# An extra Silu activation on the Scalar engine at the start of the S5 scan phase

A Trainium2 kernel in raw Bass, reviewed for correctness before it was run.

## The reference

~~~python
import math
import jax, jax.numpy as jnp
from jax import lax
import numpy as np
D_MODEL = 2048
BATCH = 1
SEQ = 256
DEPTH = 2
CHUNK = 64
N_MIXERS = 2
N_GDN_LAYERS = (DEPTH + 1) // 2
N_S5_LAYERS = DEPTH // 2
GDN_K_HEADS = 16
GDN_V_HEADS = 32
GDN_HEAD_K = 128
GDN_HEAD_V = 128
GDN_CONV = 4
GDN_KEY_DIM = GDN_K_HEADS * GDN_HEAD_K
GDN_VAL_DIM = GDN_V_HEADS * GDN_HEAD_V
GDN_CONV_DIM = 2 * GDN_KEY_DIM + GDN_VAL_DIM
GDN_PROJ_DIM = GDN_CONV_DIM + GDN_VAL_DIM + 2 * GDN_V_HEADS
S5_GROUP_CH = 16
S5_GROUPS = D_MODEL // S5_GROUP_CH
S5_STATE = 64
FF_DIM = 4 * D_MODEL
PLE_DIM = 256
NORM_EPS = 1e-6
L2_EPS = 1e-6
kernel_name = 'hybrid_gdn_s5_stream_encoder'
def rms_norm(x, g):
    xf = x.astype(jnp.float32)
    y = xf * lax.rsqrt(jnp.mean(xf * xf, axis=-1, keepdims=True) + NORM_EPS)
    return (y * g.astype(jnp.float32)).astype(x.dtype)
def l2_normalize(x):
    xf = x.astype(jnp.float32)
    return xf * lax.rsqrt(jnp.sum(xf * xf, axis=-1, keepdims=True) + L2_EPS)
def causal_depthwise_conv(x, w):
    k, c = w.shape
    return lax.conv_general_dilated(
        x, w[:, None, :].astype(x.dtype), window_strides=(1,), padding=[(k - 1, 0)],
        dimension_numbers=('NWC', 'WIO', 'NWC'), feature_group_count=c)
def gated_delta_rule_chunked(q, k, v, g, beta):
    bsz, seq, nh, dk = q.shape
    dv = v.shape[-1]
    nc = seq // CHUNK
    def to_chunks(t):
        return t.reshape(bsz, nc, CHUNK, nh, -1).transpose(0, 3, 1, 2, 4)
    q, k, v = to_chunks(q), to_chunks(k), to_chunks(v)
    g = to_chunks(g[..., None])[..., 0]
    beta = to_chunks(beta[..., None])[..., 0]
    gc = jnp.cumsum(g, axis=-1)
    idx = jnp.arange(CHUNK)
    causal = idx[:, None] >= idx[None, :]
    strict = idx[:, None] > idx[None, :]
    decay = jnp.where(causal, jnp.exp(jnp.minimum(gc[..., :, None] - gc[..., None, :], 0.0)), 0.0)
    kb = k * beta[..., None]
    m = jnp.where(strict, jnp.einsum('bhnid,bhnjd->bhnij', kb, k) * decay, 0.0)
    eye = jnp.eye(CHUNK, dtype=m.dtype)
    t_inv = lax.linalg.triangular_solve(eye + m, jnp.broadcast_to(eye, m.shape),
                                        left_side=True, lower=True, unit_diagonal=True)
    u = jnp.einsum('bhnij,bhnjd->bhnid', t_inv, v * beta[..., None])
    w = jnp.einsum('bhnij,bhnjd->bhnid', t_inv, kb * jnp.exp(gc)[..., None])
    qk = jnp.where(causal, jnp.einsum('bhnid,bhnjd->bhnij', q, k) * decay, 0.0)
    g_last = gc[..., -1]
    qg = q * jnp.exp(gc)[..., None]
    kd = k * jnp.exp(g_last[..., None] - gc)[..., None]
    def step(state, xs):
        qg_n, kd_n, w_n, u_n, qk_n, gl_n = xs
        v_new = u_n - jnp.einsum('bhck,bhkv->bhcv', w_n, state)
        o_n = (jnp.einsum('bhck,bhkv->bhcv', qg_n, state)
               + jnp.einsum('bhij,bhjv->bhiv', qk_n, v_new))
        state = state * jnp.exp(gl_n)[..., None, None] + jnp.einsum('bhck,bhcv->bhkv', kd_n, v_new)
        return state, o_n
    s0 = jnp.zeros((bsz, nh, dk, dv), jnp.float32)
    xs = tuple(jnp.moveaxis(t, 2, 0) for t in (qg, kd, w, u, qk, g_last))
    _, o = lax.scan(step, s0, xs)
    return o.transpose(1, 0, 3, 2, 4).reshape(bsz, seq, nh, dv)
def gdn_mixer(hn, w_in, conv_w, a_log, dt_bias, o_norm, w_out):
    bsz, seq, _ = hn.shape
    proj = hn @ w_in
    qkv = proj[..., :GDN_CONV_DIM]
    z = proj[..., GDN_CONV_DIM:GDN_CONV_DIM + GDN_VAL_DIM]
    b = proj[..., GDN_CONV_DIM + GDN_VAL_DIM:GDN_CONV_DIM + GDN_VAL_DIM + GDN_V_HEADS]
    a = proj[..., GDN_CONV_DIM + GDN_VAL_DIM + GDN_V_HEADS:]
    qkv = jax.nn.silu(causal_depthwise_conv(qkv, conv_w))
    q = qkv[..., :GDN_KEY_DIM].reshape(bsz, seq, GDN_K_HEADS, GDN_HEAD_K)
    k = qkv[..., GDN_KEY_DIM:2 * GDN_KEY_DIM].reshape(bsz, seq, GDN_K_HEADS, GDN_HEAD_K)
    v = qkv[..., 2 * GDN_KEY_DIM:].reshape(bsz, seq, GDN_V_HEADS, GDN_HEAD_V).astype(jnp.float32)
    rep = GDN_V_HEADS // GDN_K_HEADS
    q = jnp.repeat(l2_normalize(q), rep, axis=2) * (GDN_HEAD_K ** -0.5)
    k = jnp.repeat(l2_normalize(k), rep, axis=2)
    beta = jax.nn.sigmoid(b.astype(jnp.float32))
    g = -jnp.exp(a_log.astype(jnp.float32)) * jax.nn.softplus(a.astype(jnp.float32) + dt_bias.astype(jnp.float32))
    o = gated_delta_rule_chunked(q, k, v, g, beta)
    o = rms_norm(o, o_norm) * jax.nn.silu(z.reshape(bsz, seq, GDN_V_HEADS, GDN_HEAD_V).astype(jnp.float32))
    return o.reshape(bsz, seq, GDN_VAL_DIM).astype(hn.dtype) @ w_out
def s5_mixer(hn, w_in, lam_re, lam_im, log_step, b_re, b_im, c_re, c_im, d_skip, w_out):
    bsz, seq, _ = hn.shape
    u = (hn @ w_in).astype(jnp.float32)
    ug = u.reshape(bsz, seq, S5_GROUPS, S5_GROUP_CH).astype(jnp.complex64)
    lam = lax.complex(lam_re.astype(jnp.float32), lam_im.astype(jnp.float32))
    step = jnp.exp(log_step.astype(jnp.float32))[:, None]
    lam_bar = jnp.exp(lam * step)
    b_bar = lax.complex(b_re.astype(jnp.float32), b_im.astype(jnp.float32)) * ((lam_bar - 1.0) / lam)[..., None]
    bu = jnp.einsum('bsgc,gpc->bsgp', ug, b_bar)
    a = jnp.broadcast_to(lam_bar, bu.shape)
    def combine(left, right):
        a1, x1 = left
        a2, x2 = right
        return a1 * a2, a2 * x1 + x2
    _, states = lax.associative_scan(combine, (a, bu), axis=1)
    c = lax.complex(c_re.astype(jnp.float32), c_im.astype(jnp.float32))
    y = jnp.einsum('bsgp,gcp->bsgc', states, c).real.reshape(bsz, seq, D_MODEL)
    y = y + d_skip.astype(jnp.float32) * u
    h = jax.nn.gelu(y).astype(hn.dtype)
    vg = h @ w_out
    return vg[..., :D_MODEL] * jax.nn.sigmoid(vg[..., D_MODEL:])
def squared_relu_mlp(hn, w_up, w_down):
    return jnp.square(jax.nn.relu(hn @ w_up)) @ w_down
def setup_inputs(seed: int = 0) -> dict:
    key = jax.random.key(seed)
    ks = iter(jax.random.split(key, 40))
    def normal(shape, scale):
        return jax.random.normal(next(ks), shape, jnp.float32) * scale
    def gain(shape):
        return 1.0 + normal(shape, 0.02)
    x = normal((BATCH, SEQ, D_MODEL), 1.0)
    p = normal((DEPTH, BATCH, SEQ, PLE_DIM), 1.0)
    norm_mix = gain((DEPTH, D_MODEL))
    norm_mlp = gain((DEPTH, D_MODEL))
    norm_ple = gain((DEPTH, D_MODEL))
    norm_final = gain((D_MODEL,))
    gdn_w_in = normal((N_GDN_LAYERS, D_MODEL, GDN_PROJ_DIM), D_MODEL ** -0.5)
    gdn_conv_w = normal((N_GDN_LAYERS, GDN_CONV, GDN_CONV_DIM), GDN_CONV ** -0.5)
    gdn_a_log = jnp.log(jax.random.uniform(next(ks), (N_GDN_LAYERS, GDN_V_HEADS), jnp.float32, 1.0, 16.0))
    dt = jnp.exp(jax.random.uniform(next(ks), (N_GDN_LAYERS, GDN_V_HEADS), jnp.float32,
                                    math.log(1e-3), math.log(1e-1)))
    gdn_dt_bias = dt + jnp.log(-jnp.expm1(-dt))
    gdn_o_norm = gain((N_GDN_LAYERS, GDN_HEAD_V))
    gdn_w_out = normal((N_GDN_LAYERS, GDN_VAL_DIM, D_MODEL), GDN_VAL_DIM ** -0.5)
    s5_w_in = normal((N_S5_LAYERS, D_MODEL, D_MODEL), D_MODEL ** -0.5)
    n_idx = jnp.arange(S5_STATE, dtype=jnp.float32)
    s5_lam_re = -0.5 + normal((N_S5_LAYERS, S5_GROUPS, S5_STATE), 0.01)
    s5_lam_im = math.pi * n_idx + normal((N_S5_LAYERS, S5_GROUPS, S5_STATE), 0.01)
    s5_log_step = jax.random.uniform(next(ks), (N_S5_LAYERS, S5_GROUPS), jnp.float32,
                                     math.log(1e-3), math.log(1e-1))
    s5_b_re = normal((N_S5_LAYERS, S5_GROUPS, S5_STATE, S5_GROUP_CH), (2 * S5_GROUP_CH) ** -0.5)
    s5_b_im = normal((N_S5_LAYERS, S5_GROUPS, S5_STATE, S5_GROUP_CH), (2 * S5_GROUP_CH) ** -0.5)
    s5_c_re = normal((N_S5_LAYERS, S5_GROUPS, S5_GROUP_CH, S5_STATE), S5_STATE ** -0.5)
    s5_c_im = normal((N_S5_LAYERS, S5_GROUPS, S5_GROUP_CH, S5_STATE), S5_STATE ** -0.5)
    s5_d = normal((N_S5_LAYERS, D_MODEL), 1.0)
    s5_w_out = normal((N_S5_LAYERS, D_MODEL, 2 * D_MODEL), D_MODEL ** -0.5)
    mlp_w_up = normal((DEPTH, D_MODEL, FF_DIM), D_MODEL ** -0.5)
    mlp_w_down = normal((DEPTH, FF_DIM, D_MODEL), FF_DIM ** -0.5)
    ple_w_proj = normal((DEPTH, PLE_DIM, D_MODEL), PLE_DIM ** -0.5)
    ple_w_gate = normal((DEPTH, D_MODEL, D_MODEL), D_MODEL ** -0.5)
    return {'x': x, 'p': p, 'norm_mix': norm_mix, 'norm_mlp': norm_mlp, 'norm_ple': norm_ple,
            'norm_final': norm_final, 'gdn_w_in': gdn_w_in, 'gdn_conv_w': gdn_conv_w,
            'gdn_a_log': gdn_a_log, 'gdn_dt_bias': gdn_dt_bias, 'gdn_o_norm': gdn_o_norm,
            'gdn_w_out': gdn_w_out, 's5_w_in': s5_w_in, 's5_lam_re': s5_lam_re, 's5_lam_im': s5_lam_im,
            's5_log_step': s5_log_step, 's5_b_re': s5_b_re, 's5_b_im': s5_b_im, 's5_c_re': s5_c_re,
            's5_c_im': s5_c_im, 's5_d': s5_d, 's5_w_out': s5_w_out, 'mlp_w_up': mlp_w_up,
            'mlp_w_down': mlp_w_down, 'ple_w_proj': ple_w_proj, 'ple_w_gate': ple_w_gate}
def reference(x, p, norm_mix, norm_mlp, norm_ple, norm_final, gdn_w_in, gdn_conv_w, gdn_a_log,
              gdn_dt_bias, gdn_o_norm, gdn_w_out, s5_w_in, s5_lam_re, s5_lam_im, s5_log_step,
              s5_b_re, s5_b_im, s5_c_re, s5_c_im, s5_d, s5_w_out, mlp_w_up, mlp_w_down,
              ple_w_proj, ple_w_gate):
    h = x
    for i in range(DEPTH):
        j = i // N_MIXERS
        hn = rms_norm(h, norm_mix[i])
        if i % N_MIXERS == 0:
            mix = gdn_mixer(hn, gdn_w_in[j], gdn_conv_w[j], gdn_a_log[j], gdn_dt_bias[j],
                            gdn_o_norm[j], gdn_w_out[j])
        else:
            mix = s5_mixer(hn, s5_w_in[j], s5_lam_re[j], s5_lam_im[j], s5_log_step[j],
                           s5_b_re[j], s5_b_im[j], s5_c_re[j], s5_c_im[j], s5_d[j], s5_w_out[j])
        h = h + mix.astype(h.dtype)
        h = h + squared_relu_mlp(rms_norm(h, norm_mlp[i]), mlp_w_up[i], mlp_w_down[i]).astype(h.dtype)
        gate = jax.nn.sigmoid((rms_norm(h, norm_ple[i]) @ ple_w_gate[i]).astype(jnp.float32))
        h = h + (gate * (p[i] @ ple_w_proj[i]).astype(jnp.float32)).astype(h.dtype)
    return rms_norm(h, norm_final)
_drawn_inputs = setup_inputs
def setup_inputs(seed=0):
    import zlib
    import numpy as np
    out = dict(_drawn_inputs(seed))
    spreads = {}
    factors = {'norm_mix': 2.997,
     'norm_mlp': 2.721,
     'norm_ple': 64.0,
     'norm_final': 7.443,
     'gdn_o_norm': 4.522,
     's5_lam_re': 64.0,
     's5_lam_im': 25.416,
     's5_log_step': 29.608,
     's5_b_re': 35.664,
     's5_b_im': 35.736,
     's5_c_re': 35.952,
     's5_c_im': 34.84}
    for name, (base, spread) in spreads.items():
        noise = np.random.default_rng([zlib.crc32(name.encode()), seed]).standard_normal(out[name].shape)
        drawn = base * np.exp(spread * noise) if base else spread * noise
        out[name] = __import__('jax').numpy.asarray(drawn.astype(out[name].dtype))
    for name, factor in factors.items():
        out[name] = (out[name] * factor).astype(out[name].dtype)
    return out
~~~

## The kernel before

This version passed the check below.

Parts that the change does not touch are left out, as marked.

~~~python
import math
from contextlib import ExitStack
import concourse.bass as bass
from concourse import mybir
ALU = mybir.AluOpType
ACT = mybir.ActivationFunctionType
F32 = mybir.dt.float32
F32R = mybir.dt.float32r
def span(x, n):
    return slice(x, x + n) if isinstance(x, int) else bass.ds(x, n)
P = 128
NT = 256
D = 2048
KT = D // P
FF = 4 * D
KH = 16
QUARTERS = 4
QK = KT // QUARTERS
EPS = 1e-6
MAGIC = 12582912.0
C_ID, C_ONE, C_U, C_SAME, C_M16, C_L1, C_L2, C_HALF, C_T, C_PAR = 0, 128, 256, 384, 512, 640, 768, 896, 1152, 1408
C_EPS = 1414
V_MIX, V_MLP, V_PLE, V_FIN, V_D = 0, 32, 64, 96, 112
H_BETA, H_GC, H_BEXP, H_KD, H_G, H_BHALF, H_GLAST, H_COLS = 0, 4, 8, 12, 16, 20, 24, 32
GDN_CHUNKS = 6 * KH
N_PARAMS = 20
TWO_PI_EXACT = 2 * math.pi
TWO_PI = 6.283185
PI_BELOW = 3.1415925
TP1, TP2 = 6.28125, 2029 / 2 ** 20
TP3 = 2 * math.pi - TP1 - TP2
class Sems:
    def __init__(self, nc, ctx):
        self._nc, self._ctx, self._made = nc, ctx, {}
    def __call__(self, name):
        if name not in self._made:
            self._made[name] = self._ctx.enter_context(self._nc.semaphore(name))
        return self._made[name]
def trunk(nc, t, out):
    with ExitStack() as ctx:
        S = Sems(nc, ctx)
        def sb(name, shape, dt=F32, scope=ctx):
            return scope.enter_context(nc.sbuf_tensor(name, shape, dt))
        bank = [ctx.enter_context(nc.psum_tensor(f"bank{i}", [P, 512], F32)) for i in range(8)]
# ... lines 45 to 70 left out
        eps = sb("eps", [P, 1])
        tcol = sb("tcol", [P, 6])
        tq = sb("tq", [P, 2, 1])
        tiles_ = sb("tiles", [P, 6, NT])
# ... lines 75 to 108 left out
        T = [gs(f"T{i}", [P, 4, P]) for i in range(6)]
# ... lines 110 to 132 left out
        h_dram = nc.dram_tensor("h_scratch", (P, KT, NT), F32, kind="Internal").ap()
        turns_dram = nc.dram_tensor("turns_scratch", (KT, P, 4, NT), F32, kind="Internal").ap()
# ... lines 135 to 155 left out
        N_CHUNKS = n0
# ... lines 157 to 246 left out
        K_FINAL, H_FINAL = k, upd
# ... lines 248 to 668 left out
        def _(se):
# ... lines 670 to 691 left out
            A_(conv_w[:, :, :].rearrange("p a b -> p (a b)"), A[:, P:3 * P])
            link(A_(cf[:, 0:2, :].rearrange("p a b -> p (a b)"), A[:, 3 * P:4 * P]))
            A_(cf[:, 2, :], B[:, 0:64], ACT.Exp).then_inc(S("vectors_ready"), 2)
            for g in range(8):
                se.wait_ge(S("x_turned"), g + 1)
                se.wait_ge(S("x_squared"), 2)
                A_(h0[:, 2 * g:2 * g + 2, :].rearrange("p k n -> p (k n)"), (C, Dk, E, F)[g % 4][:, :]).then_inc(S("h0_ready"), 1)
            bh = mid[:, 0:2, :].rearrange("p a n -> p (a n)")
            A_(bh, ba_w[:, :]).then_inc(S("ba_hi"), 1)
            se.wait_ge(S("vectors_ready"), 2)
            for kt in range(KT):
                se.wait_ge(S("x_turned"), 8 + kt // 2 + 1)
                A_(act[:, kt, 0:NT], (C, Dk, E, F)[kt // 2 % 4][:, (kt % 2) * NT:(kt % 2 + 1) * NT],
                   scale=vec[:, V_MIX + kt:V_MIX + kt + 1]).then_inc(S("x_hi"), 1)
            se.wait_ge(S("setup_vectors"), 1)
            A_(cf[:, 5, :], cf[:, 4, :], ACT.Exp).then_inc(S("setup_functions"), 1)
            se.wait_ge(S("setup_vectors"), 2)
            A_(cf[:, 11, :], cf[:, 10, :], ACT.Sin)
            A_(cf[:, 12, :], cf[:, 10, :], ACT.Sin, scale=0.5).then_inc(S("setup_functions"), 1)
            se.wait_ge(S("setup_vectors"), 3)
            A_(cf[:, 13, :], cf[:, 13, :], ACT.Sin).then_inc(S("setup_functions"), 1)
            se.wait_ge(S("ba_done"), 1)
            v = A[:, 0:P].rearrange("p (b k h) -> p b k h", b=2, k=2)
            gv = lambda i: ga[:, i, :].rearrange("p (b h) -> p b h", b=2)
            A_(gv(0), v[:, :, 0, :], ACT.Exp, scale=-1.0).then_inc(S("setup_functions"), 1)
            A_(abias[:, 2, :], abias[:, 0, :], ACT.Exp).then_inc(S("setup_functions"), 1)
            se.wait_ge(S("setup_vectors"), 5)
            A_(ga[:, 5, :], ga[:, 4, :], ACT.Exp, scale=-1.0).then_inc(S("setup_functions"), 1)
            se.wait_ge(S("setup_vectors"), 6)
            A_(ga[:, 6, :], ga[:, 5, :], ACT.Ln).then_inc(S("setup_functions"), 1)
            se.wait_ge(S("gc_done"), 1)
            A_(ga[:, 9, :], B[:, 0:64], ACT.Exp)
            A_(ga[:, 1, :], B[:, 128:192], ACT.Exp)
            A_(ga[:, 3, :], B[:, 192:256], ACT.Exp).then_inc(S("setup_functions"), 1)
            se.wait_ge(S("setup_vectors"), 8)
            A_(ga[:, 11, :], ga[:, 11, :], ACT.Exp).then_inc(S("setup_functions"), 1)
            def gate_tanh(n, par, src, ready, v_ready, first=False):
                se.wait_ge(S(ready), v_ready)
                if not first:
                    se.wait_ge(S("gated"), n - 1)
                A_(tanh[:, par, :], src, ACT.Tanh, scale=0.5).then_inc(S("tanh_ready"), 1)
            def front(hd, j, first=False):
                n = 6 * hd + j
                half_copy(se, n + 1, n, j % 2, first=first)
                gate_tanh(n, j % 2, y[:, j, :], "conv_done", 4 * hd + j + 1, first)
            def front_z(r, j):
                n = 6 * r + 4 + j
                half_copy(se, n + 1, n, j)
                gate_tanh(n, j, z[:, j, :], "acc_freed", n + 1)
            for n in range(4):
                for q in range(QUARTERS):
                    split_hi(se, n + 1, q, (n + 1) % 3, (n + 1) // 3 + 1, reused=n + 1 >= 2, par=(n + 1) % 2)
                if n < 3:
                    front(0, n, first=n < 2)
            def squares(r):
                se.wait_ge(S("gated"), 6 * r + 2)
                A_(sq[:, :, :].rearrange("p m q -> p (m q)"), y[:, 0:2, :].rearrange("p a n -> p (a n)"),
                   ACT.Square).then_inc(S("sq_ready"), 1)
            def inverse_lengths(r):
                se.wait_ge(S("ssum"), r + 1)
                rn_ = rn[:, :, :].rearrange("p m q -> p (m q)")
                A_(rn_, Dk[:, :], ACT.Ln, scale=0.25, bias=eps[:, 0:1]).then_inc(S("lengths_read"), 1)
                se.wait_ge(S("lengths_read"), r + 1)
                A_(rn_, rn_, ACT.Exp, scale=-0.5).then_inc(S("qk_inverse"), 1)
            def core(r, s):
                w = lambda name, k=1, o=1: se.wait_ge(S(name), k * r + o)
                fl = lambda a: a[:, :, :].rearrange("p m q -> p (m q)")
                if s == 0:
                    w("gcrow")
                    A_(fl(erow), C[:, :], ACT.Exp).then_inc(S("erow_ready"), 1)
                elif s == 1:
                    w("d1_ready")
                    A_(fl(D1), fl(D1), ACT.Exp, scale=-1.0).then_inc(S("D1_ready"), 1)
                    w("d2_ready")
                    A_(fl(qkT), fl(qkT), ACT.Exp).then_inc(S("D2_ready"), 1)
                elif s == 3:
                    w("PT_turned")
                    A_(fl(PT), A[:, :]).then_inc(S("PT_ready"), 1)
                elif s == 4:
                    w("P2_done")
                    w("L_ready")
                    A_(fl(P2), C[:, :]).then_inc(S("P2_ready"), 1)
                    w("hs_ready")
                    w("vk_turned")
                    for m in range(4):
                        mm = A_(Vb[:, m, :], Dk[:, m * P:(m + 1) * P], scale=hs[:, H_BHALF + m:H_BHALF + m + 1])
                    mm.then_inc(S("Vb_ready"), 1)
                elif s == 5:
                    w("P4_done")
                    A_(fl(P4), C[:, :]).then_inc(S("P4_ready"), 1)
                    for m in range(4):
                        mm = A_(Kbe[:, m, :], E[:, (m // 2) * P:(m // 2 + 1) * P], scale=hs[:, H_BEXP + m:H_BEXP + m + 1])
                    mm.then_inc(S("Kbe_ready"), 1)
                elif s == 6:
                    w("P8_done")
                    A_(fl(P8), C[:, :]).then_inc(S("P8_ready"), 1)
                    for m in range(4):
                        mm = A_(kd[:, m, :], E[:, (m // 2) * P:(m // 2 + 1) * P], scale=hs[:, H_KD + m:H_KD + m + 1])
                    mm.then_inc(S("kd_ready"), 1)
                elif s == 8:
                    w("D1_turned")
                    A_(fl(Dm), C[:, :]).then_inc(S("Dm_ready"), 1)
                elif s == 9:
                    w("W1_done")
                    A_(fl(WT), A[:, :]).then_inc(S("WT_ready"), 1)
                elif s == 11:
                    w("D2_turned")
                    A_(fl(Dm), A[:, :]).then_inc(S("Dm_ready"), 1)
                    w("W2_done")
                    A_(fl(WT), F[:, :]).then_inc(S("WT_ready"), 1)
                elif s == 13:
                    w("W_done")
                    A_(fl(nW), F[:, :], scale=-1.0).then_inc(S("nW_ready"), 1)
                elif s == 20:
                    w("ot_done")
                    A_(fl(osq), B[:, :], ACT.Square).then_inc(S("osq_ready"), 1)
                elif s == 21:
                    w("osum_done")
                    if not (isinstance(r, int) and r == KH - 1):
                        w("qkn_ready", 1, 2)
                    A_(fl(orn), E[:, :], ACT.Ln, scale=1.0 / (128 * 128), bias=eps[:, 0:1]).then_inc(S("o_log"), 1)
                    w("o_log")
                    A_(fl(orn), fl(orn), ACT.Exp, scale=-0.5).then_inc(S("o_inverse"), 1)
                elif s == 22:
                    w("oy_ready")
                    A_(mid[:, span(2 * r, 2), 0:NT] if not isinstance(r, int) else mid[:, 2 * r:2 * r + 2, 0:NT],
                       oy[:, :, :].rearrange("p (a m) q -> p a (m q)", a=2)).then_inc(S("mid_hi"), 1)
            def head(r, last):
                for s in range(24):
                    if s < 8 or not last:
                        c, q = s // 4, s % 4
                        m = 5 + c
                        if last and c == 1:
                            split_hi(se, GDN_CHUNKS, q, 0, landed_before(GDN_CHUNKS), par=0)
                        else:
                            split_hi(se, 6 * r + m, q, m % 3, 2 * r + m // 3 + 1, par=m % 2)
                    core(r, s)
                    if s in (4, 8):
                        front_z(r, s // 4 - 1)
                    if s in (12, 16, 20) and not last:
                        front(r + 1, s // 4 - 3)
                    if s == 2:
                        front(r, 3)
                    if s == 17 and not last:
                        squares(r + 1)
                    if s == 19 and not last:
                        inverse_lengths(r + 1)
            squares(0)
            inverse_lengths(0)
            with se.Fori(0, KH - 1) as r:
                head(r, False)
            for a in range(2):
                se.wait_ge(S(f"turn_saved{a}"), 16 * 2 * KT)
            head(KH - 1, True)
            def splits(i, name, j):
                n0, t0, rounds, chunks, tiles = plan[name]
                s = (j + 1) % 4
                n = i * 4 + (n0 + j + 1)
                for q in range(QUARTERS):
                    split_hi(se, n, q, s, i + landed_before(n0 + j + 1), par=(j + 1) % 2)
            def tile_post(name, i, j, tj):
                n0, t0, rounds, chunks, tiles = plan[name]
                tau = i * tiles + (t0 + tj)
                half_copy(se, i * 4 + (n0 + j + 1), tau, tj % 2)
                if name[:2] == "up":
                    tile = 32 * (2 * int(name[2]) + int(name[3]))
                    se.wait_ge(S("hidden"), i * 4 + (tile + j + 1))
                    A_(mid[:, span(i * 4 + j, 1), 0:NT], normed[:, j % 2, :]).then_inc(S("hidden_hi"), 1)
                elif name[:3] == "ple":
                    se.wait_ge(S("scaled"), i * 4 + (scaled_before[name] + j + 1))
                    A_(tanh[:, j % 2, :], summed[:, j % 2, :], ACT.Tanh, scale=0.5).then_inc(S("gate_tanh"), 1)
                elif name == "s5out" and j % 2:
                    se.wait_ge(S("acc_freed"), tau + 1)
                    A_(tanh[:, 1, :], summed[:, 1, :], ACT.Tanh, scale=0.5).then_inc(S("glu_tanh"), 1)
                if name in feeds and (name != "s5out" or j % 2):
                    k, gain = feeds[name]
                    tile = i * 4 + j if name[:3] == "ple" else i * 2 + j // 2
                    norm_feed_scalar(se, k, tile, j % 2 if name[:3] == "ple" else j // 2, gain, tile + (2 + h_done[name]))
            def blocks_turned(ct, j):
                se.wait_ge(S("bc_turned"), ct + 2)
                if not isinstance(ct, int) or ct:
                    se.wait_ge(S("bu_done"), ct * 4)
                if not isinstance(ct, int) or ct >= 2:
                    se.wait_ge(S("y_done"), ct * 4 - 3)
                A_(bT[:, :, :].rearrange("p a q -> p (a q)"), B[:, 0:NT])
                A_(cT[:, j % 2, :, :].rearrange("p a q -> p (a q)"), B[:, NT:2 * NT]).then_inc(S("bcT_ready"), 1)
            def gelu(step, ct):
                if step == 0:
                    se.wait_ge(S("gelu_in"), ct + 2)
                    A_(gl[:, 1, :], gl[:, 0, :], ACT.Square).then_inc(S("gelu_sq"), 1)
                elif step == 1:
                    se.wait_ge(S("gelu_arg"), ct + 1)
                    A_(gl[:, 1, :], gl[:, 1, :], ACT.Tanh, scale=math.sqrt(2 / math.pi)).then_inc(S("gelu_tanh"), 1)
                else:
                    se.wait_ge(S("gelu_ready"), ct + 1)
                    A_(mid[:, span(ct, 1), 0:NT] if not isinstance(ct, int) else mid[:, ct:ct + 1, 0:NT], gl[:, 0, :],
                       scale=0.5).then_inc(S("s5_hi"), 1)
            def s5_tile(i, j):
                n0, t0 = plan["s5in"][0:2]
                ct = i * 4 + j
                for r4 in range(4):
                    a = r4 % 2
                    if not a:
                        se.wait_ge(S(f"turn_in{r4 // 2}"), ct * 16 + 16)
                    before = two_pairs_back(i, j, r4)
                    se.wait_ge(S("rot_ready"), before)
                    A_(turn_abs[:, a, :], turn[:, r4, :], ACT.Abs).then_inc(S("turn_size"), 1)
                    se.wait_ge(S("x1_ready"), before)
                    se.wait_ge(S("x2_ready"), before)
                    for e, sign in ((1, -1), (2, 1), (3, -1)):
                        A_(rot[:, a, e, :], turn[:, r4, :], ACT.Sin, scale=sign * TWO_PI)
                    se.wait_ge(S("turn_size"), ct * 4 + (r4 + 1))
                    A_(rot[:, a, 0, :], turn_abs[:, a, :], ACT.Sin, scale=-TWO_PI,
                       bias=tcol[:, 5:6]).then_inc(S("rot_ready"), 1)
                    if ahead(i, j, 2):
                        split_hi(se, ct + (n0 + 3), r4, (j + 3) % 4, i + landed_before(n0 + j + 3), par=(j + 1) % 2)
                    if r4 == 0 and ahead(i, j, 1):
                        half_copy(se, ct + (n0 + 2), ct + (t0 + 1), (j + 1) % 2)
                    if r4 == 1 and ahead(i, j, 1):
                        blocks_turned(ct + 1, j + 1)
                    if r4 == 0 and ahead(i, j, -2):
                        gelu(2, ct - 2)
                    if r4 >= 2 and ahead(i, j, -1):
                        gelu(r4 - 2, ct - 1)
            for name, (n0, t0, rounds, chunks, tiles) in plan.items():
                last_phase = name == list(plan)[-1]
                if name[:3] == "ple":
                    l = int(name[3])
                    se.wait_ge(S("p_turned"), l + 1)
                    A_(pT[:, :, :].rearrange("p e n -> p (e n)"), E[:, :]).then_inc(S("pT_ready"), 1)
                if name == "s5in":
                    with se.Fori(0, KT // 2) as i:
                        for a in range(2):
                            norm_hi(se, i * 2 + a, gain_of[name])
                    norm_root(se, norm_of[name])
                    for c in (1, 2):
                        for q in range(QUARTERS):
                            split_hi(se, n0 + c, q, c, landed_before(n0 + c), par=c % 2)
                        if c == 1:
                            half_copy(se, n0 + 1, t0, 0)
                            se.wait_ge(S("t_in"), 16)
                            blocks_turned(0, 0)
                    s5_rounds(se, s5_tile)
                    gelu(2, KT - 2)
                    for step in range(3):
                        gelu(step, KT - 1)
                    se.wait_ge(S("rot_ready"), 1 + 4 * KT)
                    continue
                full = rounds - 1 if last_phase else rounds
                def product_round(i):
                    for j in range(4):
                        splits(i, name, j)
                        if name in norm_of and j == 0 and isinstance(i, int):
                            norm_root(se, norm_of[name])
                        if tiles == 4 or j % 2:
                            tile_post(name, i, j, j if tiles == 4 else j // 2)
                product_round(0)
                with se.Fori(1, full) as i:
                    product_round(i)
                if last_phase:
                    i = rounds - 1
                    for j in range(4):
                        if j < 3:
                            splits(i, name, j)
                        if tiles == 4 or j % 2:
                            tile_post(name, i, j, j if tiles == 4 else j // 2)
            norm_root(se, K_FINAL)
            for g in range(8):
                se.wait_ge(S("row_turned"), g + 1)
                if g >= 2:
                    se.wait_ge(S(f"stored{g % 2}"), 16 * (g // 2))
                A_(row_out[:, g % 2, :], (A, B)[g % 2][:, :]).then_inc(S("row_ready"), 1)
        @block.gpsimd
        def _(gp):
            if "s5in" not in plan:
                return
            gp.dma_start(tcol[:, :], t["constants"][:, C_PAR:C_PAR + 6]).then_inc(S("t_in"), 16)
            gp.dma_start(tw[:, 3, :], t["constants"][:, C_T:C_T + NT]).then_inc(S("tokens_in"), 16)
            gp.wait_ge(S("t_in"), 16)
            gp.wait_ge(S("tokens_in"), 16)
            gp.wait_ge(S("setup_vectors"), 4)
            big = tcol[:, 4:5].to_broadcast([P, NT])
            tokens, rest, whole = tw[:, 3, :], tw[:, 0, :], tw[:, 1, :]
            def turns(ct, r4):
                pi = 4 * ct + r4
                a = r4 % 2
                v = turning[:, a, :]
                at = span(pi, 1) if not isinstance(ct, int) else slice(pi, pi + 1)
                done = [0]
                def step(ins):
                    ins.then_inc(S("turn_step"), 1)
                    done[0] += 1
                    gp.wait_ge(S("turn_step"), pi * 9 + done[0])
                step(gp.tensor_copy(tq[:, :, :], s5v[:, 1:3, at]))
                if not isinstance(ct, int) or r4 >= 2:
                    gp.wait_ge(S(f"turn_saved{a}"), ct * 32 + 16 * (r4 // 2))
                gp.tensor_tensor(v, tokens, tq[:, 0, :].to_broadcast([P, NT]), ALU.mult)
                step(gp.tensor_tensor(rest, tokens, tq[:, 1, :].to_broadcast([P, NT]), ALU.mult))
                step(gp.tensor_tensor(whole, v, big, ALU.add))
                step(gp.tensor_tensor(whole, whole, big, ALU.subtract))
                step(gp.tensor_tensor(v, v, whole, ALU.subtract))
                step(gp.tensor_tensor(v, v, rest, ALU.add))
                step(gp.tensor_tensor(whole, v, big, ALU.add))
                step(gp.tensor_tensor(whole, whole, big, ALU.subtract))
                step(gp.tensor_tensor(v, v, whole, ALU.subtract))
                dst = turns_dram[ct] if isinstance(ct, int) else turns_dram[span(ct, 1)][0]
                gp.dma_start(dst[:, r4, :], v).then_inc(S(f"turn_saved{a}"), 16)
            for r4 in range(4):
                turns(0, r4)
            with gp.Fori(1, KT) as ct:
                for r4 in range(4):
                    turns(ct, r4)
            for a in range(2):
                gp.wait_ge(S(f"turn_saved{a}"), 16 * 2 * KT)
            gp.wait_ge(S("h_updated"), 1 + h_done["s5in"])
            def turn_load(ct, hf):
                src = turns_dram[ct] if isinstance(ct, int) else turns_dram[span(ct, 1)][0]
                gp.dma_start(turn[:, 2 * hf:2 * hf + 2, :], src[:, 2 * hf:2 * hf + 2, :]).then_inc(S(f"turn_in{hf}"), 16)
            for hf in range(2):
                turn_load(0, hf)
            gp.memset(b_blk[:, :, :, :, :].rearrange("p a r g e -> p (a r g e)"), 0.0).then_inc(S("blk_zero"), 1)
            gp.wait_ge(S("blk_zero"), 1)
            def spread(i, j):
                ct = i * 4 + j
                a = j % 2
                gp.wait_ge(S(f"bc_in{a}"), i * 128 + 64 * (j // 2 + 1))
                q4 = span(i * 16 + 4 * j, 4) if not isinstance(i, int) else slice(16 * i + 4 * j, 16 * i + 4 * j + 4)
                co = [s5v[:, 3 + e, q4].unsqueeze(2).to_broadcast([P, 4, 16]) for e in range(2)]
                for e, (x, y_) in enumerate(((0, 0), (1, 1), (0, 1), (1, 0))):
                    mm = gp.tensor_tensor(b_t[:, e, :].rearrange("p (r e) -> p r e", r=4), b_in[:, a, x, :, :], co[y_], ALU.mult)
                mm.then_inc(S("b_products"), 1)
                gp.wait_ge(S("b_products"), ct + 1)
                gp.wait_ge(S("bc_turned"), 1 + ct)
                for g in range(2):
                    rws = slice(64 * g, 64 * g + 64)
                    bt = lambda e: b_t[rws, e, :].rearrange("p (r e) -> p r e", r=4)
                    gp.tensor_tensor(b_blk[rws, 0, :, g, :], bt(0), bt(1), ALU.subtract)
                    gp.tensor_tensor(b_blk[rws, 1, :, g, :], bt(2), bt(3), ALU.add).then_inc(S("blk_half"), 1)
                    gp.wait_ge(S("blk_half"), ct * 2 + g + 1)
                for e in range(2):
                    mm = gp.tensor_tensor(c_blk[:, e, :, :], c_in[:, a, e, :].unsqueeze(1).to_broadcast([P, 2, 64]),
                                          tcol[:, 2 * e:2 * e + 2].unsqueeze(2).to_broadcast([P, 2, 64]), ALU.mult)
                mm.then_inc(S("spread"), 1)
            def turn_forward(i, j):
                for r4 in range(4):
                    pi = i * 16 + (4 * j + r4)
                    a = r4 % 2
                    gp.wait_ge(S("scanned"), pi + 1)
                    gp.wait_ge(S("y_done"), two_pairs_back(i, j, r4))
                    gp.tensor_tensor(x2[:, a, :, :], st[:, a, :, :], rot[:, a, 2:4, :], ALU.mult).then_inc(S("x2_ready"), 1)
                    if r4 == 2 and ahead(i, j, 2):
                        spread(i, j + 2)
                    if r4 % 2 and ahead(i, j, 1):
                        turn_load(i * 4 + (j + 1), r4 // 2)
            spread(0, 0)
            spread(0, 1)
            s5_rounds(gp, turn_forward)
        @block.vector
        def _(ve):
            for name in ("mid_lo", "o_normed", "x1_ready", "x2_ready", "s5_lo", "gelu_in", "glu_ready", "act_ready", "h_updated", "proj_read", "hidden_lo"):
                ve.sem_inc(S(name), 1)
            link_n = [0]
            def link(ins):
                link_n[0] += 1
                ins.then_inc(S("vector_setup"), 1)
                ve.wait_ge(S("vector_setup"), link_n[0])
            TT, TS, STT = ve.tensor_tensor, ve.tensor_scalar, ve.scalar_tensor_tensor
            ve.wait_ge(S("params_in"), 16 * N_PARAMS)
            ve.tensor_copy(rows[0:64, 4, :].rearrange("p (g q) -> p g q", g=2),
                           ls2[0:64, :].unsqueeze(2).to_broadcast([64, 2, 64])).then_inc(S("steps_ready"), 1)
            for q in range(QUARTERS):
                split_lo(ve, 0, q, 0, 0)
            ve.wait_ge(S("x_squared"), 3)
            link(ve.reciprocal(stat[:, 4:6], stat[:, 2:4]))
            ve.wait_ge(S("x_turned"), 8)
            for b in range(2):
                TS(xn[:, b, :], xn[:, b, :], stat[:, 4 + b:5 + b], None, ALU.mult).then_inc(S("x_scaled"), 1)
            ve.wait_ge(S("ba_hi"), 1)
            TT(mid[:, 2:4, :].rearrange("p a n -> p (a n)"), ba_w[:, :],
               mid[:, 0:2, :].rearrange("p a n -> p (a n)").bitcast(F32), ALU.subtract).then_inc(S("ba_lo"), 1)
            for kt in range(KT):
                ve.wait_ge(S("x_hi"), 2 * (kt // 2) + 2)
                STT(act[:, kt, NT:2 * NT], (C, Dk, E, F)[kt // 2 % 4][:, (kt % 2) * NT:(kt % 2 + 1) * NT],
                    vec[:, V_MIX + kt:V_MIX + kt + 1], act[:, kt, 0:NT].bitcast(F32), ALU.mult,
                    ALU.subtract).then_inc(S("act_ready0"), 1)
            c_ = lambda i: cf[:, i, :]
            s_ = lambda i: s5v[:, i, :]
            ve.wait_ge(S("vectors_ready"), 2)
            TT(c_(4), c_(0), c_(2), ALU.mult).then_inc(S("setup_vectors"), 1)
            link(TT(c_(3), c_(1), c_(2), ALU.mult))
            link(TS(c_(8), c_(3), 1 / TWO_PI_EXACT, MAGIC, ALU.mult, ALU.add))
            link(TS(c_(8), c_(8), MAGIC, None, ALU.subtract))
            link(STT(c_(10), c_(8), -TP1, c_(3), ALU.mult, ALU.add))
            link(STT(c_(10), c_(8), -TP2, c_(10), ALU.mult, ALU.add))
            link(STT(c_(10), c_(8), -TP3, c_(10), ALU.mult, ALU.add))
            TS(c_(10), c_(10), PI_BELOW, -PI_BELOW, ALU.min, ALU.max).then_inc(S("setup_vectors"), 1)
            ve.wait_ge(S("setup_vectors"), 2)
            link(TS(c_(14), c_(10), 1 / TWO_PI_EXACT, 4096.0, ALU.mult, ALU.mult))
            link(TS(c_(14), c_(14), MAGIC, MAGIC, ALU.add, ALU.subtract))
            link(TS(s_(1), c_(14), 1 / 4096.0, None, ALU.mult))
            link(STT(c_(14), s_(1), -TP1, c_(10), ALU.mult, ALU.add))
# ... lines 1093 to 1391 left out
            def s5_tile(i, j):
                n0, t0 = plan["s5in"][0:2]
                ct = i * 4 + j
                for r4 in range(4):
                    pi = i * 16 + (4 * j + r4)
                    X = (C, Dk, E, F)[r4][:, :].rearrange("p (a n) -> p a n", a=2)
# ... lines 1398 to 1476 left out
_INS = ["x", "p", "norm_mix", "norm_mlp", "norm_ple", "norm_final", "gdn_w_in", "gdn_conv_w", "gdn_a_log",
# ... lines 1478 to 1492 left out
def kernel(**inputs):
# ... lines 1494 to 1499 left out
    for name in _INS + ["constants"]:
        a = _constants() if name == "constants" else _np.ascontiguousarray(inputs[name])
        arrays[f"in_{name}_dram"] = a
        tensors[name] = nc.dram_tensor(f"in_{name}_dram", a.shape, _mybir.dt.from_np(a.dtype), kind="ExternalInput").ap()
    out = nc.dram_tensor("out_0_dram", (1, NT, D), _mybir.dt.float32, kind="ExternalOutput").ap()
# ... lines 1505 to 1508 left out
~~~

## The change

The change issues a one-column Silu activation on the Scalar engine as it enters the first S5 tile, ahead of that phase's Sin, Abs, Tanh and Square work. It appears meant to bring in, once and early, an activation table set that serves the following functions, so that the phase switches tables less often. It runs only in the unrolled first tile and works in place on a small resident constant tile, and it adds no new buffer or semaphore.

~~~diff
--- before.py
+++ after.py
@@ -888,8 +888,10 @@
                        scale=0.5).then_inc(S("s5_hi"), 1)
             def s5_tile(i, j):
                 n0, t0 = plan["s5in"][0:2]
                 ct = i * 4 + j
+                if isinstance(i, int) and i == 0 and j == 0:
+                    A_(tcol[:, 0:1], tcol[:, 0:1], ACT.Silu)
                 for r4 in range(4):
                     a = r4 % 2
                     if not a:
                         se.wait_ge(S(f"turn_in{r4 // 2}"), ct * 16 + 16)
~~~

## The check

The check is the build for the chip, then a run in the instruction-level simulator with its race detector on. The run must end, and the outputs must be finite and agree with the reference within bounds. The ways it can end:

A. it passes
B. a data race: two accesses to the same memory (SBUF, PSUM or DRAM) that nothing orders, a PSUM bank conflict among them
C. a semaphore race: a wait that different increments can meet, or an increment or clear that is not ordered with a wait and can change what the wait sees
D. deadlock or hang: instructions wait on each other for ever, whether the build finds the cycle, the simulator stops, or the run times out
E. NaN or inf turns up in an output or on the way
F. wrong values: finite, but they differ from the reference by more than the check allows
G. a read of memory that was never written or still holds another tile's data, or an access out of bounds
H. the build refuses the kernel: no space, an operand or instruction that the hardware rules do not allow, or a check of the builder such as low-precision accumulation
I. the chip stops the program with an error

## The review, before the run

**What is added.** When `i` is the integer 0 and `j == 0`, the Scalar engine runs `A_(tcol[:, 0:1], tcol[:, 0:1], ACT.Silu)`. The call reads and writes column 0 of `tcol`. It has no wait in front of it and no `then_inc` behind it.

**Who else uses `tcol`.**
- GpSimd's DMA fills all six columns and raises `t_in`. The Scalar engine has passed `se.wait_ge(S("t_in"), 16)` before it enters `s5_rounds`, so the load is ordered before the Silu.
- Column 4 is `big` in `turns`, and column 5 is the bias of the Scalar engine's own Sin. The Silu touches neither.
- Columns 0 to 3 are read by `spread`, through `tcol[:, 2 * e:2 * e + 2]`, to build `c_blk`. With `e == 0` this reads column 0 for every `ct`, so column 0 is live data.

**Ordering against each spread.**
- `spread(0, 0)`: the Scalar engine's `blocks_turned(0, 0)` waits for `bc_turned >= 2`. GpSimd waits for `1 + ct`, which at `ct = 0` must be met before any block is turned, so the count evidently starts at 1. The value 2 then means block 0 has been transposed, after `spread(0, 0)` built it. This read is ordered before the Silu.
- `spread(0, 1)`: GpSimd runs it directly after `spread(0, 0)`. Its waits are `bc_in1`, `b_products >= 2`, `bc_turned >= 2` and its own `blk_half` counts. None of them depends on the Silu.
- In the other direction, the visible Scalar waits of this phase before the Silu are `t_in`, `bc_turned >= 2` and those inside `norm_root`, `split_hi` and `half_copy`, which serve the norm, weight chunks and accumulators. None waits for block 1 to be spread. Block 1 is first awaited by `blocks_turned(ct + 1, j + 1)` at `r4 == 1`, after the Silu.
- So `bc_turned = 2` releases both engines. The Scalar engine makes two copies from bank B, possibly a split, and then writes column 0. GpSimd makes four `b_blk` operations and then reads column 0. Nothing orders the write and the read.
- `spread(0, 2)` and later: these follow `scanned >= 3` in `turn_forward`. That should depend on `rot_ready`, raised by the Scalar engine after the Silu, so these reads look ordered.

**Values.** Even with an order the result would be wrong. The `C_PAR` name and the `[P, 2]` broadcast suggest per-group masks. A 0 stays 0 under Silu, but a 1 becomes about 0.73 and a 2 about 1.76. From block 2 on, the real part of C would be scaled wrongly in half the groups. The values stay finite.

**Checked and found safe.**
- Semaphore counts do not change, because the added instruction increments nothing.
- The guard fires once: it needs `i` to be the integer 0 and `j == 0`, which holds for the first tile only.
- Shapes match: `[P, 1]` in and out, fp32 in SBUF, exactly in place.
- The tile was written before the read, so no uninitialised bytes are involved.
- No PSUM bank is touched, and no wait is added that could form a cycle.
- Silu is a listed activation function. The Trainium skill's ScalarE activation page says tables load as named sets and a load is placed before each activation that needs one, so a set change costs time only.

**Least trusted place.** The unordered pair is the in-place write of `tcol[:, 0:1]` against the `c_blk` multiply of `spread(0, 1)`. The race detector should report it before any output is compared. The wrong mask is the second fault behind it.

Chances: A 3%, B 82%, C 1%, D 1%, E 1%, F 8%, G 1%, H 2%, I 1%.

Forecast: B

## The result

The version failed with a data race.

~~~text
RaceCondition: Single-core race (core 0)
WRITE(tcol) without proper synchronization with prior op READ(tcol) which is Pool instruction #733, but this WRITE is only synchronized with Pool instructions through #724.
Prior Instruction I-12221 :  PL TensorTensor wait:S[blk_half]>=4 out=[dt.float32@c_blk_set:[[256, 128], [1, 128]]] in=[dt.float32@c_in_set+128:[[256, 128], [0, 2], [1, 64]], dt.float32@tcol_set:[[6, 128], [1, 2], [0, 64]]] op=AluOpType.mult 
Current Instruction I-9517 : ACT Activation out=[dt.float32@tcol_set:[[6, 128], [1, 1]]] in=[dt.float32@tcol_set:[[6, 128], [1, 1]], 0, 1, 0] func=ActivationFunctionType.Silu 
~~~

## The repair

A later version passed the same check. Against the failing version:

~~~diff
--- before.py
+++ after.py
@@ -63,18 +63,19 @@
         g4 = ExitStack()
         sb("below_last_pair", [P, 2 * KT - 2, 2 * NT], F32, g4)
         tw = sb("tw", [P, 4, NT], F32, g4)
         g4.close()
         mid = sb("mid", [P, 2 * KT, 2 * NT], F32R)
         raw = [sb(f"raw{i}", [P, KT * P]) for i in range(3)]
         w_hi = [sb(f"w_hi{i}", [P, KT * P], F32R) for i in range(2)]
         w_lo = [sb(f"w_lo{i}", [P, KT * P], F32R) for i in range(2)]
         eps = sb("eps", [P, 1])
+        warm = sb("warm", [P, 1])
         tcol = sb("tcol", [P, 6])
         tq = sb("tq", [P, 2, 1])
         tiles_ = sb("tiles", [P, 6, NT])
         half = tiles_[:, 0:2, :]
         summed = tiles_[:, 2:4, :]
         tanh = tiles_[:, 4:6, :]
         cf = tiles_[:, 2:6, :].rearrange("p a n -> p (a n)").rearrange("p (c q) -> p c q", c=16)
         x2 = tiles_[:, 2:6, :].rearrange("p (s e) n -> p s e n", s=2)
         turning = tiles_[:, 2:4, :]
@@ -883,29 +884,29 @@
                     se.wait_ge(S("gelu_arg"), ct + 1)
                     A_(gl[:, 1, :], gl[:, 1, :], ACT.Tanh, scale=math.sqrt(2 / math.pi)).then_inc(S("gelu_tanh"), 1)
                 else:
                     se.wait_ge(S("gelu_ready"), ct + 1)
                     A_(mid[:, span(ct, 1), 0:NT] if not isinstance(ct, int) else mid[:, ct:ct + 1, 0:NT], gl[:, 0, :],
                        scale=0.5).then_inc(S("s5_hi"), 1)
             def s5_tile(i, j):
                 n0, t0 = plan["s5in"][0:2]
                 ct = i * 4 + j
-                if isinstance(i, int) and i == 0 and j == 0:
-                    A_(tcol[:, 0:1], tcol[:, 0:1], ACT.Silu)
                 for r4 in range(4):
                     a = r4 % 2
                     if not a:
                         se.wait_ge(S(f"turn_in{r4 // 2}"), ct * 16 + 16)
                     before = two_pairs_back(i, j, r4)
                     se.wait_ge(S("rot_ready"), before)
                     A_(turn_abs[:, a, :], turn[:, r4, :], ACT.Abs).then_inc(S("turn_size"), 1)
                     se.wait_ge(S("x1_ready"), before)
                     se.wait_ge(S("x2_ready"), before)
+                    if isinstance(i, int) and i == 0 and j == 0 and r4 == 0:
+                        A_(warm[:, :], eps[:, 0:1], ACT.Silu)
                     for e, sign in ((1, -1), (2, 1), (3, -1)):
                         A_(rot[:, a, e, :], turn[:, r4, :], ACT.Sin, scale=sign * TWO_PI)
                     se.wait_ge(S("turn_size"), ct * 4 + (r4 + 1))
                     A_(rot[:, a, 0, :], turn_abs[:, a, :], ACT.Sin, scale=-TWO_PI,
                        bias=tcol[:, 5:6]).then_inc(S("rot_ready"), 1)
                     if ahead(i, j, 2):
                         split_hi(se, ct + (n0 + 3), r4, (j + 3) % 4, i + landed_before(n0 + j + 3), par=(j + 1) % 2)
                     if r4 == 0 and ahead(i, j, 1):
                         half_copy(se, ct + (n0 + 2), ct + (t0 + 1), (j + 1) % 2)
~~~

## Which parts matter

Each of these was run through the same check:

- only the part of the repair at lines 72 to 72 (from `tcol = sb("tcol", [P, 6])`) of the failing version: failed with a data race, as before
- only the part of the repair at lines 892 to 893 (from `if isinstance(i, int) and i == 0 and j == 0:`) of the failing version: passed the check

## Why

The fault is `A_(tcol[:, 0:1], tcol[:, 0:1], ACT.Silu)` in the Scalar engine's `s5_tile`, at the first unrolled tile. It writes column 0 of `tcol` in place, and GpSimd still reads that column.

The reader is `spread`, which multiplies `c_in` by `tcol[:, 2 * e:2 * e + 2]` to make `c_blk`. With `e == 0` it reads columns 0 and 1.

The message identifies the trip. The read carries `wait:S[blk_half]>=4`, and `spread` waits for `ct * 2 + g + 1`, which is 4 at `ct = 1`, `g = 1`. The operand `c_in_set+128` agrees: with 128 elements per value of `a`, it is `a = 1`, `e = 0`. The read is therefore the first `c_blk` multiply of `spread(0, 1)`.

The other number fits as well. Between the last multiply of `spread(0, 0)` and this read lie four multiplies into `b_t` and four operations into `b_blk`, which is eight. If waits are not numbered, that last multiply of `spread(0, 0)` stands nine places before #733, which is #724.

Events run as follows:
- GpSimd calls `spread(0, 0)` and then `spread(0, 1)`.
- The Scalar engine's last link to this work before the Silu is `blocks_turned(0, 0)`, which waits for `bc_turned >= 2`. That covers block 0.
- GpSimd needs the same `bc_turned >= 2` inside `spread(0, 1)`, so one value releases both engines.
- The Scalar engine goes on through the chunk-2 `split_hi` calls to the Silu. No printed wait there covers block 1, which it first awaits in `blocks_turned(ct + 1, j + 1)` at `r4 == 1`, after the Silu.

In the simulated order the read came first and the write followed. The checker objected because nothing forces that order.

Taking the Silu at lines 892 to 893 out is what repairs the kernel: that part alone passed. Adding `warm` at line 72 alone failed as before, since it left the write in place. The full repair also passed. Its new call `A_(warm[:, :], eps[:, 0:1], ACT.Silu)` only reads `eps` and writes a tile that no printed line reads, so it restores the warm-up without touching `tcol`. The passing part shows that the warm-up is not needed for a correct result. The later position, after the `x1_ready` and `x2_ready` waits, is not shown to matter.

This is a cure and not a silencing. With the write gone, no printed line changes `tcol` after its load. An added wait alone would have left column 0 overwritten by its Silu for every `spread` after it, because nothing printed reloads it.

Not settled: the contents of the six `C_PAR` columns are left out, so how wrong the values would have been, and whether they would have exceeded the bounds, is not run. Whether the reads from `spread(0, 2)` onward are fully ordered after the Silu is also not run, since the check stopped at this pair.

## On a chip

Yes, very likely: the engines run independently, and the Trainium skill's architecture page calls unsynchronised access to the same memory a real hazard, so block 1 could be built from the old or the new column. The code adds a second harm, since every `spread` that runs after the Silu would read the Silu'd column, which alters the `e == 0` half of `c_blk` unless Silu leaves the column's values as they are, as it does zeros. Neither was run on a chip.

## The review in hindsight

The review was right about both the cause and the letter. The deciding step was following the readers of `tcol` into `spread` and then noting that "`bc_turned = 2` releases both engines", with block 1 first awaited only after the Silu. The tool's pair is the one it called least trusted, down to the `c_blk` multiply of `spread(0, 1)`.

One detail was looser than the code. It wrote "two copies from bank B, possibly a split", yet the `for c in (1, 2)` loop plainly makes four `split_hi` calls for `c = 2` between `blocks_turned(0, 0)` and `s5_rounds`. The conclusion does not depend on it, because the review had treated the waits in `split_hi` as serving weight chunks. Its reading of the columns as masks, with example values of 1 and 2, was a guess about left-out contents; the mask reading was worded as a suggestion, but "Even with an order the result would be wrong" was stated flatly. That wrong values would follow behind the race was not shown by any run.

## What to carry to other kernels

When an instruction is added only for its side effect, such as a warm-up, its output is still a write: list every reader and writer of that tile on every engine, find the wait that orders each one, and check whether a later reader still needs the old value. In-place use of a constant tile is the risky choice, because another engine may run one block ahead and still need the old value. Give such an instruction its own output tile with no readers; that version, which also moved the call later, passed here, while adding the tile without moving the write off `tcol` did not.
